# A change to a kernel

A Trainium2 kernel in raw Bass. Each change is traced through the code before it is run; then its result is given, and at the end why.

## The inputs

From the reference program:

~~~python
D_MODEL = 1024
BATCH = 1
SEQ = 1024
DEPTH = 1
DEC_BATCH = 1
DEC_SEQ = 32
PAST_LEN = 256
CHUNK = 64
N_META = 16
A_HEADS = 8
A_KV_HEADS = 2
A_GROUP = A_HEADS // A_KV_HEADS
A_HEAD_DIM = 64
A_Q = A_HEADS * A_HEAD_DIM
A_KV = A_KV_HEADS * A_HEAD_DIM
IDX_HEADS = 8
IDX_DIM = 64
IDX_Q = IDX_HEADS * IDX_DIM
TOPK_MAX = 256
Q_BLOCK = 128
B_HEADS = 4
B_KEY_DIM = 128
B_VAL_DIM = 128
B_KW = B_HEADS * B_KEY_DIM
B_WIDTH = B_HEADS * B_VAL_DIM
REC_BLOCK = 16
D_FF = 2816
ALPHA = (2.0 * DEPTH) ** 0.25
BETA = (8.0 * DEPTH) ** -0.25
LN_EPS = 1e-5
RMS_EPS = 1e-6
NEG_INF = -1e30
IN_SPLIT = (A_Q, A_KV, A_KV, IDX_Q, IDX_DIM, IDX_HEADS, B_KW, B_KW, B_WIDTH, B_WIDTH, D_MODEL, D_MODEL)
IN_TOTAL = A_Q + 2 * A_KV + IDX_Q + IDX_DIM + IDX_HEADS + 2 * B_KW + 2 * B_WIDTH + 2 * D_MODEL
kernel_name = 'hybrid_dsa_hgrn2_streaming_step'
_drawn_inputs = setup_inputs
def setup_inputs(seed: int = 0) -> dict:
    key = jax.random.key(seed)
    ks = iter(jax.random.split(key, 64))
    def nrm(shape, scale=1.0):
        return jax.random.normal(next(ks), shape, jnp.float32) * scale
    din = D_MODEL ** -0.5
    in_scales = (din, din, din * BETA, din, din, din, din, din, din * BETA, din, din, din)
    w_in = jnp.concatenate([nrm((DEPTH, D_MODEL, n), s) for n, s in zip(IN_SPLIT, in_scales)], axis=-1)
    return {
        'x_prompt': nrm((BATCH, SEQ, D_MODEL)),
        'x_sample': nrm((DEC_BATCH, DEC_SEQ, D_MODEL)),
        'cache_k': nrm((DEPTH, DEC_BATCH, PAST_LEN, A_KV_HEADS, A_HEAD_DIM)),
        'cache_v': nrm((DEPTH, DEC_BATCH, PAST_LEN, A_KV_HEADS, A_HEAD_DIM), BETA),
        'cache_kidx': nrm((DEPTH, DEC_BATCH, PAST_LEN, IDX_DIM)),
        'state_hgrn': nrm((DEPTH, DEC_BATCH, B_HEADS, B_KEY_DIM, B_VAL_DIM), 0.5),
        'meta': nrm((N_META, D_MODEL)),
        'ln1_g': 1.0 + nrm((DEPTH, D_MODEL), 0.02),
        'ln1_b': nrm((DEPTH, D_MODEL), 0.02),
        'ffn1_wg': nrm((DEPTH, D_MODEL, D_FF), din),
        'ffn1_wu': nrm((DEPTH, D_MODEL, D_FF), din),
        'ffn1_wd': nrm((DEPTH, D_FF, D_MODEL), (D_FF ** -0.5) * BETA),
        'w_in': w_in,
        'lb_param': nrm((DEPTH + 1, B_KW), 0.1),
        'g_norm': 1.0 + nrm((DEPTH, B_HEADS, B_VAL_DIM), 0.02),
        'w_a_proj': nrm((DEPTH, A_Q, D_MODEL), (A_Q ** -0.5) * BETA),
        'w_b_proj': nrm((DEPTH, B_WIDTH, D_MODEL), (B_WIDTH ** -0.5) * BETA),
        'w_out': nrm((DEPTH, D_MODEL, D_MODEL), din * BETA),
        'ln2_g': 1.0 + nrm((DEPTH, D_MODEL), 0.02),
        'ln2_b': nrm((DEPTH, D_MODEL), 0.02),
        'ffn2_wg': nrm((DEPTH, D_MODEL, D_FF), din),
        'ffn2_wu': nrm((DEPTH, D_MODEL, D_FF), din),
        'ffn2_wd': nrm((DEPTH, D_FF, D_MODEL), (D_FF ** -0.5) * BETA),
        'ln3_g': 1.0 + nrm((DEPTH, D_MODEL), 0.02),
        'ln3_b': nrm((DEPTH, D_MODEL), 0.02),
    }
def setup_inputs(seed=0):
    import zlib
    import numpy as np
    out = dict(_drawn_inputs(seed))
    spreads = {}
    factors = {'cache_k': 5.162,
     'cache_v': 3.524,
     'cache_kidx': 3.097,
     'state_hgrn': 3.796,
     'g_norm': 33.451,
     'ln2_g': 7.743,
     'ln2_b': 16.633,
     'ln3_g': 22.963,
     'ln3_b': 23.809}
    for name, (base, spread) in spreads.items():
        noise = np.random.default_rng([zlib.crc32(name.encode()), seed]).standard_normal(out[name].shape)
        drawn = base * np.exp(spread * noise) if base else spread * noise
        out[name] = __import__('jax').numpy.asarray(drawn.astype(out[name].dtype))
    for name, factor in factors.items():
        out[name] = (out[name] * factor).astype(out[name].dtype)
    return out
~~~

## The kernel

This version passes the check below. Parts that the changes do not touch are left out, as marked.

~~~python
from contextlib import ExitStack
import concourse.bass as bass
from concourse import mybir
F32 = mybir.dt.float32
F32R = mybir.dt.float32r
BF16 = mybir.dt.bfloat16
I32 = mybir.dt.int32
ALU = mybir.AluOpType
ACT = mybir.ActivationFunctionType
AX = mybir.AxisListType
P = 128
D = 1024
KD = D // P
N_META, SEQ, DEC, PAST = 16, 1024, 32, 256
LP = N_META + SEQ
T = LP + DEC
# ... lines 17 to 23 left out
HEADS, DH = 8, 64
QB = 128
NB = SEQ // QB
TOPK = 256
TOPK_S = (PAST + DEC) // 4
NS = PAST + DEC
BH, DK = 4, 128
RB = 80
NRB = LP // RB
# ... lines 33 to 47 left out
class Core:
    def __init__(self, nc):
        self.nc, self.sems = nc, []
    def sem(self, name):
        self.sems.append(self.nc.alloc_semaphore(name=name))
        return self.sems[-1]
# ... lines 54 to 57 left out
    def sb(self, stack, name, shape, dtype=F32):
        return stack.enter_context(self.nc.sbuf_tensor(name, shape, dtype))
    def ps(self, stack, name, shape):
        return stack.enter_context(self.nc.psum_tensor(name, shape, F32))
# ... lines 62 to 130 left out
        sb = lambda n, s: c.sb(st, f"{name}_{n}", s)
        self.gamma, self.beta, self.eps, self.ones = sb("gamma", [P, KD]), sb("beta", [P, KD]), sb("eps", [P, 1]), sb("ones", [P, P])
        self.sd, self.rstd = sb("sd", [P, 358]), sb("rstd", [P, 358])
        self.sq = sb("sq", [P, 2, 2, 358]) if scratch is None else scratch
# ... lines 135 to 216 left out
def ffn(c, dram, name, norm_name=None):
# ... lines 218 to 221 left out
    with ExitStack() as st:
        sb = lambda n, s, d=F32: c.sb(st, f"{name}_{n}", s, d)
        sem = lambda n: c.sem(f"{name}_{n}")
# ... lines 225 to 232 left out
        gate = sb("gate", [P, 2, 358])
# ... lines 234 to 411 left out
def last_norm(c, dram, name):
    nc = c.nc
    NT = len(TT)
    with ExitStack() as st:
        sb = lambda n, s, d=F32: c.sb(st, f"{name}_{n}", s, d)
        sem = lambda n: c.sem(f"{name}_{n}")
# ... lines 418 to 422 left out
        gb_in, eps_set, turned, stat, aggr, sqrt, recip, norm, scaled, shifted = (
# ... lines 424 to 493 left out
class QueryStack:
    def __init__(self, c, name, stack, pairs):
        self.stack, self.pairs = stack, pairs
        self.hi_done, self.lo_done, self.crossed = (c.sem(f"{name}_{n}") for n in ("qhi", "qlo", "qx"))
    def parts(self, n, tile):
        for i, head in enumerate(self.pairs[n]):
            here, there = (slice(0, DH), slice(DH, P)) if i == 0 else (slice(DH, P), slice(0, DH))
            for at, t0, w in QUERY_COLS:
                yield here, there, head, slice(at, at + w), tile[here, t0:t0 + w]
    def heads(self, act, n, tile):
        for here, _, head, cols, q in self.parts(n, tile):
            act.activation(self.stack[here, head, cols], q, ACT.Copy).then_inc(self.hi_done, 1)
    def rests(self, dve, n, tile):
        for i, (here, _, head, cols, q) in enumerate(self.parts(n, tile)):
            dve.wait_ge(self.hi_done, 4 * n + i + 1)
            dve.tensor_tensor(q, q, self.stack[here, head, cols].bitcast(F32), ALU.subtract).then_inc(self.lo_done, 1)
        for i, (_, there, head, cols, q) in enumerate(self.parts(n, tile)):
            dve.wait_ge(self.lo_done, 4 * n + i + 1)
            dve.tensor_copy(self.stack[there, head, cols], q).then_inc(self.crossed, 1)
def product_stacked(pe, out, queries, k_hi, k_lo):
    pe.matmul(out, queries, k_hi, start=True, stop=False)
    return pe.matmul(out, queries, k_lo, start=False, stop=True)
class Projection:
    def __init__(self, c, st, name, w, tiles, banks):
        self.c, self.w, self.tiles, self.banks = c, w.rearrange("(k p) m -> p k m", p=P), tiles, banks
        self.raw = c.sb(st, f"{name}_raw", [P, 2, KD, P])
        self.hi = c.sb(st, f"{name}_hi", [P, 2, KD, P], F32R)
        self.lo = c.sb(st, f"{name}_lo", [P, 2, KD, P], F32R)
        self.ps = [c.ps(st, f"{name}_ps{i}", [P, 512]) for i in range(banks)]
        self.loaded = [c.sem(f"{name}_loaded{i}") for i in range(2)]
        self.hi_done, self.lo_done, self.mm, self.drained = (
            c.sem(f"{name}_{n}") for n in ("hi_done", "lo_done", "mm", "drained"))
# ... lines 526 to 532 left out
    def split_hi(self, act, n):
# ... lines 534 to 536 left out
        act.activation(self.hi[:, n % 2], self.raw[:, n % 2], ACT.Copy).then_inc(self.hi_done, 1)
    def split_lo(self, pool, n):
        pool.wait_ge(self.hi_done, n + 1)
        pool.tensor_tensor(self.lo[:, n % 2], self.raw[:, n % 2], self.hi[:, n % 2].bitcast(F32),
                           ALU.subtract).then_inc(self.lo_done, 1)
# ... lines 542 to 551 left out
    def drain(self, act, n, i, outs, func=ACT.Copy, scale=1.0):
# ... lines 553 to 566 left out
SPILLED = [(col, j, func) for col, m, func in ((C_BI, 4, ACT.Copy), (C_BG, 4, ACT.Silu), (C_GA, 8, ACT.Sigmoid),
                                               (C_GB, 8, ACT.Sigmoid)) for j in range(m)]
SP_BI, SP_BG, SP_GA, SP_GB = 0, 4, 8, 16
def index_and_project(c, dram):
# ... lines 571 to 582 left out
    with ExitStack() as st:
        sb = lambda n, s, d=F32: c.sb(st, f"ix_{n}", s, d)
        sem = lambda n: c.sem(f"ix_{n}")
# ... lines 586 to 588 left out
        ks_t = sb("ks_t", [P, NS])
        ks_hi, ks_lo = sb("ks_hi", [P, NS], F32R), sb("ks_lo", [P, NS], F32R)
        k_hi, k_lo = c.k_hi, c.k_lo
        queries = QueryStack(c, "ix", c.q_stack, [(2 * j, 2 * j + 1) for j in range(4)])
        k_hi_done, k_lo_done, ks_hi_done, ks_lo_done = (sem(n) for n in ("khi", "klo", "kshi", "kslo"))
# ... lines 594 to 604 left out
        ps_s = [c.ps(st, f"ix_ps{i}", [P, 512]) for i in range(3)]
        ki_turned, ki_done, ki_out = sem("ki_turned"), sem("ki_done"), sem("ki_out")
        kidx_in, wi_turned, wi_done, kidx_mm, ks_done, k_crossed = (
            sem(n) for n in ("kidx_in", "wi_mm", "wi", "kidx_mm", "ks", "kx"))
        s_mm, relu_done, acc_done = sem("s_mm"), sem("relu"), sem("acc")
        qs_set, dist_set, d = sem("qs"), sem("dist"), sem("d")
        spilled = [sem(f"spilled{i}") for i in range(3)]
        norm = Norm(c, st, "ln1", ps_s, 4.0 * LN_EPS,
                    scratch[:, 0:4 * 358].rearrange("p (a b t) -> p a b t", a=2, b=2))
        h_out = [sem(f"h_out{i}") for i in range(3)]
# ... lines 615 to 622 left out
        blocks = [(n, b, QB) for n, b in enumerate(range(1, NB))] + [(NB - 1, "s", DEC)]
# ... lines 624 to 626 left out
        with nc.Block() as block:
# ... lines 628 to 647 left out
            def _(pool):
                norm.constants(pool)
                pool.iota(dist[:].bitcast(I32), [[-1, LP]], base=LP - P, channel_multiplier=1).then_inc(dist_set, 1)
# ... lines 651 to 659 left out
            def _(pe):
# ... lines 661 to 688 left out
                pe.wait_ge(queries.crossed, 16)
                pe.wait_ge(k_crossed, 2)
# ... lines 691 to 693 left out
                for n, (b, h, k0, w) in enumerate(units):
                    if n >= 3:
                        pe.wait_ge(relu_done, n - 2)
                    at, hi, lo = (0, ks_hi, ks_lo) if b == "s" else (DEC + QB * b, k_hi, k_lo)
                    product_stacked(pe, ps_s[n % 3][:, 0:w], c.q_stack[:, h, at:at + QB], hi[:, k0:k0 + w],
                                    lo[:, k0:k0 + w]).then_inc(s_mm, 1)
# ... lines 700 to 705 left out
            def _(act):
# ... lines 707 to 721 left out
                for n in range(NI):
# ... lines 723 to 729 left out
                    else:
                        act.activation(k_hi[0:DH], ik, ACT.Copy).then_inc(k_hi_done, 1)
                def drain(n, i):
# ... lines 733 to 735 left out
                    elif m < 8:
                        pr.drain(act, n, i, c.aq[:, m - 4, :], scale=qscale[:, m - 4:m - 3])
                    elif m < 10:
                        pr.drain(act, n, i, c.ak if m == 8 else c.av)
# ... lines 740 to 746 left out
                act.wait_ge(queries.crossed, 16)
                for n, (b, h, k0, w) in enumerate(units):
                    m = DEC if b == "s" else QB
                    act.wait_ge(s_mm, n + 1)
                    if n >= 3:
                        act.wait_ge(acc_done, n - 2)
                    act.activation(relu[0:m, n % 3, 0:w], ps_s[n % 3][0:m, 0:w], ACT.Relu).then_inc(relu_done, 1)
# ... lines 754 to 756 left out
                for n in range(NI + EARLY // 3, NTL):
# ... lines 758 to 764 left out
                    if m >= 0:
                        pr.wait_drained(act, n)
                        act.dma_start(c.spill[m], c.y[:, 5 + m % 3, :]).then_inc(spilled[m % 3], 16)
# ... lines 768 to 770 left out
            def _(dve):
# ... lines 772 to 780 left out
                dve.tensor_copy(ks_t[:, 0:PAST], ps_misc[:, P:3 * P]).then_inc(ks_done, 1)
                pr.wait_drained(dve, NI - 1)
                dve.tensor_copy(ks_t[0:DH, PAST:NS], ik[:, LP:T]).then_inc(ks_done, 1)
                dve.tensor_copy(ks_t[DH:P, PAST:NS], ik[:, LP:T]).then_inc(ks_done, 1)
                dve.wait_ge(k_hi_done, 1)
                dve.tensor_tensor(k_lo[0:DH], ik, k_hi[0:DH].bitcast(F32), ALU.subtract).then_inc(k_lo_done, 1)
                dve.tensor_copy(k_hi[DH:P], k_hi[0:DH]).then_inc(k_crossed, 1)
                dve.wait_ge(k_lo_done, 1)
                dve.tensor_copy(k_lo[DH:P], k_lo[0:DH]).then_inc(k_crossed, 1)
                dve.wait_ge(ks_done, 3)
                dve.tensor_copy(ks_hi[:], ks_t[:]).then_inc(ks_hi_done, 1)
                dve.wait_ge(ks_hi_done, 1)
                dve.tensor_tensor(ks_lo[:], ks_t[:], ks_hi[:].bitcast(F32), ALU.subtract).then_inc(ks_lo_done, 1)
# ... lines 794 to 796 left out
                dve.tensor_scalar(wi[:, 1:NB, :], turned[:, 0:NB - 1, 0:HEADS], scale, None, ALU.mult).then_inc(wi_done, 1)
                dve.tensor_scalar(wi[0:DEC, NB, :], turned[0:DEC, NB - 1, 0:HEADS], scale, None, ALU.mult).then_inc(wi_done, 1)
                dve.wait_ge(ki_turned, 1)
                for t, (t0, n) in enumerate(TT):
                    bank = pr.ps[3] if t < 8 else ps_misc
                    dve.tensor_copy(ki_tok[0:n, t, :], bank[0:n, t % 8 * DH:(t % 8 + 1) * DH]).then_inc(ki_done, 1)
                dve.wait_ge(wi_done, 2)
                for n, (b, h, k0, w) in enumerate(units):
# ... lines 805 to 810 left out
                    else:
                        dve.wait_ge(acc_done, index[(b, h - 1, k0)] + 1)
# ... lines 813 to 860 left out
                with dve.Fori(0, 31) as r:
# ... lines 862 to 873 left out
                    dve.wait_ge(d, r * per + (at + 1 + len(blocks)))
                    dve.tensor_scalar(take[:], cnt[:], TOPK - 0.5, bit_f[:, 0:1], ALU.is_ge, ALU.mult).then_inc(d, 1)
                    dve.wait_ge(d, r * per + (at + 2 + len(blocks)))
# ... lines 877 to 888 left out
                for n, b, rows in blocks:
# ... lines 890 to 892 left out
                    z0 = LP - P - PAST if b == "s" else LP - P - N_META - QB * b
# ... lines 894 to 900 left out
                    step(dve.scalar_tensor_tensor(out=r_, in0=s, scalar=thr[0:rows, n:n + 1], in1=r_,
                                                  op0=ALU.is_lt, op1=ALU.add))
                    settled()
                    step(dve.scalar_tensor_tensor(out=s, in0=r_, scalar=FAR, in1=dist[0:rows, z0:z0 + keys],
                                                  op0=ALU.mult, op1=ALU.add))
                    settled()
# ... lines 907 to 916 stand in the diff
            att.append(("V", n - 1))
            if (n - 1) % HEADS == 1 and n > HEADS:
                att.append(("X", (n - 1) // HEADS - 1))
    att.append(("X", att_blocks - 1))
    rec = [("g", h) for h in range(BH)] + [("e", q) for q in range(2 * 4 * BH)] + [("G", 0)]
# ... lines 922 to 924 left out
    rec += [("n", h) for h in range(BH)]
    out, done = [], 0
    for i, part in enumerate(att):
        out.append(part)
        share = (i + 1) / len(att) * 1.12
        while done < len(rec) and (done + 1) / len(rec) <= share:
            out.append(rec[done])
            done += 1
    return out + rec[done:]
def mixers(c, dram):
    nc = c.nc
    NT = len(TT)
    blocks = []
# ... lines 938 to 947 left out
    order = pass_order(len(blocks), NRT)
    piece_at, turn_at = {}, {}
    n_piece = n_turn = 0
    for what, n in order:
        if what == "S":
            piece_at[n] = n_piece
            n_piece += len(pieces(blocks[units[n][0]][2]))
        elif what == "T":
            tiles = (blocks[units[n][0]][2] + P - 1) // P
            turn_at["T", n] = n_turn
            n_turn += (tiles + 3) // 4
        elif what == "X":
            turn_at["X", n] = n_turn
            n_turn += 1
    fx, vals, rq = c.y[:, 0:4, :], c.y[:, 4:8, :], c.rq
    def token_span(m):
        return (m * RB, RB) if m < NRB else (LP, DEC)
    with ExitStack() as st:
        sb = lambda n, s, d=F32: c.sb(st, f"mx_{n}", s, d)
        sem = lambda n: c.sem(f"mx_{n}")
# ... lines 968 to 973 stand in the diff
        total, inv = sb("total", [P, 2, HEADS]), sb("inv", [P, HEADS])
        o_tok = sb("o_tok", [P, HEADS * DH])
        ps_s = [c.ps(st, f"mx_s{i}", [P, 512]) for i in range(2)]
        ps_t = [c.ps(st, f"mx_t{i}", [P, 512]) for i in range(2)]
        ps_o = c.ps(st, "mx_o", [P, 512])
        cache_in, kv_out = sem("cache"), sem("kv_out")
# ... lines 980 to 991 stand in the diff
        causal = sb("causal", [RB, BH, RB])
        state = sb("state", [P, 2, BH * DK])
        grown_state, sample_state = sb("gstate", [P, BH * DK]), sb("sstate", [P, BH * DK])
        ps_kv, ps_ao, ps_u = (c.ps(st, f"mx_r{n}", [P, 512]) for n in ("kv", "ao", "u"))
        ps_n = (ps_ao, ps_kv, ps_u)
        vals_in, gate_in, lb_in, st_in, st_out, cst = (sem(n) for n in ("vals", "gate", "lb", "st_in", "st_out", "cst"))
        diff_done, sig_done, ln_done, rest_done, d, scanned, grown, scaled, g_done = (
            sem(n) for n in ("diff", "sig", "ln", "rest", "d", "scan", "grown", "scaled", "g"))
        turned, ktok_done, vtok_done, att_mm, att_done, out_mm, out_done, st_mm, sum_done, st_done = (
            sem(n) for n in ("rturn", "rk", "rv", "amm", "att", "omm", "out", "smm", "sum", "state"))
        sq_done, r_mm, rms_done, rinv_done, on_done, gated, bounded = (
            sem(n) for n in ("sq", "r_mm", "rms", "rinv", "on", "gated", "bounded"))
        quarters = [(h, q * (T // 4)) for h in range(BH) for q in range(4)]
        NQ = len(quarters)
        prep = []
        for src, dst in ((c.ak, k_tok), (c.av, v_tok)):
            prep += [(src[:, t0:t0 + n], dst[0:n, t, :], n) for t, (t0, n) in enumerate(TT)]
        prep += [(c.av[:, LP:T], cv_tok[0:DEC, 2, :], DEC)]
        prep += [(ck_tok[:, n, :], ks_t[:, n * P:(n + 1) * P], P) for n in range(2)]
        def per_block(t):
            return t[:, 0:LP].rearrange("p (n t) -> p n t", t=RB)
        def by_head(t):
            return t.rearrange("p (h x) -> p h x", h=BH)
        with nc.Block() as block:
            @block.sync
            def _(sp):
                for r in range(2):
                    sp.dma_start(lbp[:, r, :], dram["lb_param"][r].rearrange("(h k) -> k h", k=DK),
                                 allow_slow_non_contiguous=True).then_inc(lb_in, 16)
                sp.dma_start(ck_tok[:], dram["cache_k"].rearrange("(n p) m -> p n m", p=P)).then_inc(cache_in, 16)
# ... lines 1022 to 1032 stand in the diff
                sp.dma_start(dram["new_state_s"].rearrange("h k v -> k h v"), by_head(state[:, NRT % 2])).then_inc(st_out, 16)
                sp.wait_ge(st_out, 32)
                sp.wait_ge(kv_out, n_out)
            @block.gpsimd
            def _(pool):
                pool.memset(keep[:], 1.0).then_inc(cst, 1)
# ... lines 1039 to 1043 left out
                pool.memset(keep[:, LP:LP + 1], 0.0).then_inc(cst, 1)
                pool.affine_select(out=causal[:], in_=causal[:], compare_op=ALU.is_ge, fill=0.0, base=0,
                                   pattern=[[0, BH], [1, RB]], channel_multiplier=-1).then_inc(cst, 1)
                def square(h):
                    for i, (t0, w) in enumerate(CHUNKS):
                        if h >= 1:
                            pool.wait_ge(r_mm, 3 * h + i - 2)
                        pool.tensor_tensor(sq[:, i, 0:w], rq[:, h, t0:t0 + w], rq[:, h, t0:t0 + w], ALU.mult).then_inc(sq_done, 1)
                pool.wait_ge(out_done, NRT)
                pool.wait_ge(gate_in, 32)
                square(0)
                for h in range(BH):
                    if h + 1 < BH:
                        square(h + 1)
                    for i, (t0, w) in enumerate(CHUNKS):
                        out = rq[:, h, t0:t0 + w]
                        pool.wait_ge(on_done, 3 * h + i + 1)
                        pool.tensor_tensor(out, out, gate[:, h, t0:t0 + w], ALU.mult).then_inc(gated, 1)
            @block.tensor
            def _(pe):
                pe.wait_ge(cache_in, 32)
                for m, (src, dst, rows) in enumerate(prep):
                    if m >= 2:
# ... lines 1067 to 1083 stand in the diff
                    pe.wait_ge(exp_done, n + 1)
                    tiles = (keys + P - 1) // P
                    for j, k in enumerate(range(0, tiles, 4)):
                        x = turn_at["T", n] + j
                        if x >= 2:
                            pe.wait_ge(t_done, x - 1)
                        for i in range(k, min(k + 4, tiles)):
                            r = min(P, keys - i * P)
                            mm = pe.transpose(ps_t[x % 2][0:r, (i - k) * QB:(i - k) * QB + m],
                                              prob[0:m, n % (LOOK + 1), i * P:i * P + r], c.ident[0:m, 0:m])
                        mm.then_inc(t_mm, 1)
                def values(n):
                    b, h = units[n]
                    q0, m, keys, prompt, _ = blocks[b]
# ... lines 1098 to 1100 left out
                    vt = v_tok if prompt else cv_tok
                    kv = slice(DH * (h // 4), DH * (h // 4) + DH)
# ... lines 1103 to 1117 left out
                for what, n in order:
# ... lines 1119 to 1126 left out
                    elif what in "kv":
                        t0, w = token_span(n)
                        if what == "k":
                            pe.wait_ge(scaled, 2 * NQ)
# ... lines 1131 to 1155 left out
                    elif what == "o":
# ... lines 1157 to 1160 left out
                        src = state[:, n % 2] if n < NRB else sample_state
                        for h in range(BH):
                            head = slice(h * DK, (h + 1) * DK)
                            out = ps_ao[:, h * w:(h + 1) * w]
                            pe.matmul(out, src[:, head], rq[:, h, t0:t0 + w], start=True, stop=False)
                            mm = pe.matmul(out, rv_tok[0:w, n % 2, head], att[0:w, n % 2, h * w:(h + 1) * w],
                                           start=False, stop=True)
                        mm.then_inc(out_mm, 1)
                    elif what == "n":
# ... lines 1170 to 1172 left out
                            pe.wait_ge(sum_done, NRT)
                        for i, (t0, w) in enumerate(CHUNKS):
                            pe.wait_ge(sq_done, 3 * n + i + 1)
                            if n >= 1:
                                pe.wait_ge(rms_done, 3 * n + i - 2)
# ... lines 1178 to 1183 stand in the diff
                    act.activation(kk[:, h, :], fx[:, h, :], ACT.Sigmoid, scale=-1.0).then_inc(sig_done, 1)
                act.wait_ge(sig_done, 1 + BH)
                for h in range(BH):
                    act.activation(fx[:, h, :], fx[:, h, :], ACT.Sigmoid).then_inc(sig_done, 1)
                act.wait_ge(sig_done, 1 + 2 * BH)
                act.wait_ge(rest_done, 1)
                for h in range(BH):
                    act.activation(fx[:, h, :], fx[:, h, :], ACT.Ln, scale=rest[:, h:h + 1],
                                   bias=lb[:, h:h + 1]).then_inc(ln_done, 1)
                def softmax(n):
                    b, h = units[n]
                    m, keys = blocks[b][1], blocks[b][2]
# ... lines 1196 to 1198 left out
                    act.activation(prob[0:m, n % (LOOK + 1), 0:keys], prob[0:m, n % (LOOK + 1), 0:keys], ACT.Exp, bias=bias[0:m, n % 2:n % 2 + 1],
                                   scale=2.0 ** -(h + 1), accum_out=total[0:m, b % 2, h:h + 1]).then_inc(exp_done, 1)
                def keep_turned(n):
                    b, h = units[n]
                    m, keys = blocks[b][1], blocks[b][2]
                    tiles = (keys + P - 1) // P
                    for j, k in enumerate(range(0, tiles, 4)):
# ... lines 1206 to 1210 left out
                        full = min(cnt, keys // P - k)
                        if full:
                            ins = act.activation(prob_t[:, n % 2, k:k + full, 0:m],
                                                 ps_t[x % 2][:, 0:full * QB].rearrange("p (k q) -> p k q", q=QB)[:, :, 0:m], ACT.Copy)
                        if full < cnt:
# ... lines 1216 to 1223 stand in the diff
                    elif what == "X":
                        q0, m = blocks[n][0:2]
                        x = turn_at["X", n]
                        act.wait_ge(t_mm, x + 1)
                        act.activation(c.aq[:, :, q0:q0 + m], ps_t[x % 2][:].rearrange("p (j q) -> p j q", j=4)[:, :, 0:m],
                                       ACT.Copy).then_inc(t_done, 1)
                    elif what == "e":
                        h, t0 = quarters[n % NQ]
                        act.wait_ge(scanned, h + 1)
                        if n >= 2:
                            act.wait_ge(scaled, n - 1)
                        act.activation(grow[:, n % 2, :], fx[:, h, t0:t0 + T // 4], ACT.Exp,
                                       scale=1.0 if n < NQ else -1.0).then_inc(grown, 1)
                    elif what == "G":
                        act.wait_ge(g_done, 1)
                        act.activation(g[:], g[:], ACT.Exp).then_inc(g_done, 1)
                    elif what in "kv":
                        t0, w = token_span(n)
                        act.wait_ge(turned, 2 * n + (1 if what == "k" else 2))
# ... lines 1243 to 1245 left out
                        dst, done = (rk_tok, ktok_done) if what == "k" else (rv_tok, vtok_done)
                        act.activation(dst[0:w, n % 2, :], ps_kv[0:w, :], ACT.Copy).then_inc(done, 1)
                    elif what == "n":
                        for i, (t0, w) in enumerate(CHUNKS):
# ... lines 1250 to 1252 left out
                            act.activation(rms[:, i, 0:w], ps_n[i][:, 0:w], ACT.Sqrt, bias=eps[:]).then_inc(rms_done, 1)
            @block.vector
            def _(dve):
                dve.wait_ge(lb_in, 32)
                dve.tensor_tensor(lbp[:, 2, :], lbp[:, 0, :], lbp[:, 1, :], ALU.subtract).then_inc(diff_done, 1)
                for m, (src, dst, rows) in enumerate(prep):
# ... lines 1259 to 1264 stand in the diff
                dve.wait_ge(cst, 7)
                def sums(h):
                    base = 7 * h
                    dve.wait_ge(sig_done, 2 + h)
                    dve.tensor_scalar(kk[:, h, :], kk[:, h, :], rest[:, h:h + 1], None, ALU.mult).then_inc(d, 1)
                    dve.wait_ge(ln_done, h + 1)
                    dve.tensor_tensor_scan(fx[:, h, :], keep[:], fx[:, h, :], 0.0, ALU.mult, ALU.add).then_inc(d, 1)
                    dve.wait_ge(d, base + 2)
                    rows = per_block(fx[:, h, :])
                    for out, a, b in ((b_mid, RB // 2, LP + DEC // 2), (b_end, RB - 1, T - 1)):
                        dve.tensor_copy(out[:, h, 0:NRB], rows[:, :, a]).then_inc(d, 1)
                        dve.tensor_copy(out[:, h, NRB:NRT], fx[:, h, b:b + 1]).then_inc(d, 1)
                    dve.wait_ge(d, base + 6)
                    dve.tensor_scalar(fx[:, h, LP:T], fx[:, h, LP:T], b_mid[:, h, NRB:NRT], None, ALU.subtract).then_inc(d, 1)
                    dve.wait_ge(d, base + 7)
                    dve.tensor_tensor(rows, rows, b_mid[:, h, 0:NRB].unsqueeze(2).broadcast_to([P, NRB, RB]),
                                      ALU.subtract).then_inc(scanned, 1)
                    if h == BH - 1:
                        base = 7 * BH
                        dve.tensor_tensor(g[:, :, 0:NRT], b_end[:], b_mid[:], ALU.subtract).then_inc(d, 1)
# ... lines 1285 to 1289 left out
                def peaks(n):
                    b, h = units[n]
                    q0, m, keys, _, far = blocks[b]
                    parts = pieces(keys)
                    if n > LOOK:
                        dve.wait_ge(t_mm, turn_at["T", n - LOOK - 1] + ((keys_tiles(n - LOOK - 1) + 3) // 4))
                    if n >= 2:
                        dve.wait_ge(bias_done, n - 1)
                    for i, (k0, w) in enumerate(parts):
                        x = piece_at[n] + i
                        dve.wait_ge(s_mm, x + 1)
                        dve.tensor_tensor_reduce(prob[0:m, n % (LOOK + 1), k0:k0 + w], ps_s[x % 2][0:m, 0:w], far[:, k0:k0 + w], 1.0,
                                                 -3.0e38, ALU.subtract, ALU.max, peak[0:m, n % 2, i:i + 1]).then_inc(peak_done, 1)
                    dve.wait_ge(peak_done, piece_at[n] + len(parts))
# ... lines 1304 to 1307 left out
                def keys_tiles(n):
                    return (blocks[units[n][0]][2] + P - 1) // P
                def outputs(b):
                    q0, m = blocks[b][0:2]
                    dve.wait_ge(o_mm, (b + 1) * HEADS)
                    if b >= 1:
                        dve.wait_ge(otok_done, b)
                    dve.reciprocal(inv[0:m, :], total[0:m, b % 2, :]).then_inc(inv_done, 1)
                    dve.wait_ge(inv_done, b + 1)
                    if b >= 1:
                        dve.wait_ge(t_mm, turn_at["X", b - 1] + 1)
                    dve.tensor_tensor(o_tok[0:m, :].rearrange("p (h d) -> p h d", h=HEADS),
# ... lines 1320 to 1326 stand in the diff
                    elif what == "g":
                        sums(n)
                    elif what == "e":
                        h, t0 = quarters[n % NQ]
                        dve.wait_ge(grown, n + 1)
                        dst = (rq if n < NQ else kk)[:, h, t0:t0 + T // 4]
                        dve.tensor_tensor(dst, dst, grow[:, n % 2, :], ALU.mult).then_inc(scaled, 1)
                    elif what == "G":
                        dve.wait_ge(g_done, 2)
                        dve.wait_ge(st_in, 16)
                        dve.tensor_tensor(by_head(sample_state[:]), by_head(sample_state[:]),
                                          g[:, :, NRT:NRT + 1].broadcast_to([P, BH, DK]), ALU.mult).then_inc(st_done, 1)
                    elif what == "a":
# ... lines 1340 to 1343 left out
                        dst = att[0:w, n % 2, 0:BH * w]
                        dve.tensor_scalar(dst, ps_ao[0:w, 0:BH * w], 1e30, -1e30, ALU.min, ALU.max).then_inc(bounded, 1)
                        dve.wait_ge(bounded, n + 1)
                        dve.tensor_tensor(dst.rearrange("p (h t) -> p h t", h=BH), dst.rearrange("p (h t) -> p h t", h=BH),
                                          causal[0:w, :, 0:w], ALU.mult).then_inc(att_done, 1)
                    elif what == "u":
# ... lines 1350 to 1356 left out
                        dve.tensor_tensor(by_head(state[:, 1 - n % 2]), by_head(grown_state[:]),
                                          g[:, :, n:n + 1].broadcast_to([P, BH, DK]), ALU.mult).then_inc(st_done, 1)
                    elif what == "o":
                        t0, w = token_span(n)
                        dve.wait_ge(out_mm, n + 1)
                        dve.tensor_copy(rq[:, :, t0:t0 + w], by_head(ps_ao[:, 0:BH * w])).then_inc(out_done, 1)
                    elif what == "n":
                        dve.wait_ge(gate_in, 32)
                        for i, (t0, w) in enumerate(CHUNKS):
                            out = rq[:, n, t0:t0 + w]
                            dve.wait_ge(rms_done, 3 * n + i + 1)
                            dve.reciprocal(rms[:, i, 0:w], rms[:, i, 0:w]).then_inc(rinv_done, 1)
# ... lines 1369 to 1371 left out
def mixer_output(c, dram):
# ... lines 1373 to 1376 left out
    with ExitStack() as st:
        sb = lambda n, s, d=F32: c.sb(st, f"mo_{n}", s, d)
        sem = lambda n: c.sem(f"mo_{n}")
# ... lines 1380 to 1388 left out
        up_in, dn_in, sig_in = (sem(n) for n in ("up_in", "dn_in", "sig_in"))
        y_in = sem("y_in")
        x_hi_done, x_lo_done, up_hi_done, up_lo_done, dn_hi_done, dn_lo_done = (
            sem(n) for n in ("xhi", "xlo", "uphi", "uplo", "dnhi", "dnlo"))
        up_mm, mul_done, sum_done, mhi_done, mix_done, dn_mm, y_done = (
            sem(n) for n in ("up_mm", "mul", "sum", "mhi", "mix", "dn_mm", "y"))
        with nc.Block() as block:
            @block.sync
            def _(sp):
                for t in range(KD):
                    if t >= 1:
                        sp.wait_ge(up_lo_done, t)
                    for src, at in ((wa, 0), (wb, 4)):
                        sp.dma_start(up_raw[:, at:at + 4, :], src[:, :, t * P:(t + 1) * P]).then_inc(up_in, 16)
# ... lines 1403 to 1407 left out
                    sp.dma_start(sig[:, 0, :], c.spill[SP_GA + t]).then_inc(sig_in, 16)
                    sp.dma_start(sig[:, 1, :], c.spill[SP_GB + t]).then_inc(sig_in, 16)
# ... lines 1410 to 1412 left out
            def _(act):
                def split_up(t):
# ... lines 1415 to 1417 left out
                    act.activation(up_hi[:, t % 2], up_raw[:], ACT.Copy).then_inc(up_hi_done, 1)
                def split_down(t):
# ... lines 1420 to 1422 left out
                    act.activation(dn_hi[:, t % 2], dn_raw[:], ACT.Copy).then_inc(dn_hi_done, 1)
                for n, (t0, w) in enumerate(CHUNKS):
                    for g in range(2):
                        act.activation(x_hi[:, g, :, t0:t0 + w], outs[g][:, :, t0:t0 + w], ACT.Copy).then_inc(x_hi_done, 1)
# ... lines 1427 to 1436 left out
            def _(pool):
                def rest_up(t):
                    pool.wait_ge(up_hi_done, t + 1)
                    pool.tensor_tensor(up_lo[:, t % 2], up_raw[:], up_hi[:, t % 2].bitcast(F32),
                                       ALU.subtract).then_inc(up_lo_done, 1)
                def rest_down(t):
                    pool.wait_ge(dn_hi_done, t + 1)
                    pool.tensor_tensor(dn_lo[:, t % 2], dn_raw[:], dn_hi[:, t % 2].bitcast(F32),
                                       ALU.subtract).then_inc(dn_lo_done, 1)
# ... lines 1446 to 1482 left out
            def _(dve):
                def mix(t, n):
# ... lines 1485 to 1500 left out
                    dve.tensor_tensor(mix_lo[:, t % 2, t0:t0 + w], pa[:, 0:w], mix_hi[:, t % 2, t0:t0 + w].bitcast(F32),
                                      ALU.subtract).then_inc(mix_done, 1)
                for n, (t0, w) in enumerate(CHUNKS):
                    for g in range(2):
                        dve.wait_ge(x_hi_done, 2 * n + g + 1)
                        dve.tensor_tensor(x_lo[:, g, :, t0:t0 + w], outs[g][:, :, t0:t0 + w],
                                          x_hi[:, g, :, t0:t0 + w].bitcast(F32), ALU.subtract).then_inc(x_lo_done, 1)
# ... lines 1508 to 1524 left out
def build(nc, dram):
    c = Core(nc)
    c.spill = nc.dram_tensor("spill", (len(SPILLED), P, T), F32, kind="Internal").ap()
# ... lines 1528 to 1543 left out
            c.k_hi, c.k_lo = c.sb(early, "k_hi", [P, T], F32R), c.sb(early, "k_lo", [P, T], F32R)
        with ExitStack() as mixer:
            c.aq = c.sb(mixer, "aq", [P, 4, T])
            c.rq = c.sb(mixer, "rq", [P, 4, T])
            with ExitStack() as inner:
                c.ak, c.av = c.sb(inner, "ak", [P, T]), c.sb(inner, "av", [P, T])
# ... lines 1550 to 1587 left out
~~~

## The check

Each version is built for the chip and then run in the instruction-level simulator with its race detector on. The run must end, and the outputs must be finite and agree with the reference within bounds. A version can fail by a data race, a semaphore race, a deadlock, NaN or inf, wrong values, a read of memory that it has not written, or a refusal by the build. The simulator fills memory that was never written with NaN and refuses most reads of bytes that still belong to an earlier tile.

## Change 1, to the kernel above

~~~diff
--- before.py
+++ after.py
@@ -907,10 +907,12 @@
 LOOK = 2
 def pass_order(att_blocks, n_rec):
     units = att_blocks * HEADS
-    att = [("S", n) for n in range(LOOK)]
+    att = [("Q", 0)] + [("S", n) for n in range(LOOK)]
     for n in range(units + 1):
         if n + LOOK < units:
             att.append(("S", n + LOOK))
+            if (n + LOOK) % HEADS == 3 and (n + LOOK) // HEADS + 1 < att_blocks:
+                att.append(("Q", (n + LOOK) // HEADS + 1))
         if n < units:
             att.append(("T", n))
         if n >= 1:
@@ -968,6 +970,12 @@
         k_tok, v_tok = sb("k_tok", [P, NT, P]), sb("v_tok", [P, NT, P])
         ck_tok, cv_tok = sb("ck_tok", [P, 2, P]), sb("cv_tok", [P, 3, P])
         ks_t = sb("ks_t", [P, NS])
+        stack = sb("stack", [P, 2, HEADS, QB], F32R)
+        k_hi, k_lo = sb("k_hi", [P, 2, LP], F32R), sb("k_lo", [P, 2, LP], F32R)
+        ks_hi, ks_lo = sb("ks_hi", [P, 2, NS], F32R), sb("ks_lo", [P, 2, NS], F32R)
+        halves = (slice(0, DH), slice(DH, P))
+        qhi_done, qlo_done, crossed, khi_done, klo_done, k_crossed = (
+            sem(n) for n in ("qhi", "qlo", "qx", "khi", "klo", "kx"))
         prob = sb("prob", [P, LOOK + 1, LP])
         prob_t = sb("prob_t", [P, 2, NT, QB])
         peak, peak_s, bias = sb("peak", [P, 2, 3]), sb("peak_s", [P, 2, 3]), sb("bias", [P, 2])
@@ -980,12 +988,13 @@
         kv_mm, kv_done, s_mm, peak_done, bias_done, exp_done, t_mm, t_done, o_mm, inv_done, otok_done = (
             sem(n) for n in ("kv_mm", "kv", "s_mm", "peak", "bias", "exp", "t_mm", "t", "o_mm", "inv", "otok"))
         kk = sb("kk", [P, BH, T])
-        gate = sb("gate", [P, BH, T])
+        gate = fx
         lbp, lb, rest = sb("lbp", [P, 3, BH]), sb("lb", [P, BH]), sb("rest", [P, BH])
         gn, eps, ones = sb("gn", [P, BH]), sb("eps", [P, 1]), sb("ones", [P, P])
         keep = sb("keep", [P, T], BF16)
         grow = sb("grow", [P, 2, T // 4])
-        sq, rms = sb("sq", [P, 3, 358]), sb("rms", [P, 3, 358])
+        sq, rms = (c.y[:, k:k + 2, :].rearrange("p a t -> p (a t)")[:, 0:3 * 358].rearrange("p (n t) -> p n t", n=3)
+                   for k in (4, 6))
         b_mid, b_end, g = sb("bmid", [P, BH, NRT]), sb("bend", [P, BH, NRT]), sb("g", [P, BH, NRT + 1])
         rk_tok, rv_tok = sb("rk_tok", [RB, 2, BH * DK]), sb("rv_tok", [RB, 2, BH * DK])
         att = sb("att", [RB, 2, BH * RB])
@@ -1022,11 +1031,12 @@
                 sp.dma_start(cv_tok[:, 0:2, :], dram["cache_v"].rearrange("(n p) m -> p n m", p=P)).then_inc(cache_in, 16)
                 sp.dma_start(by_head(sample_state[:]), dram["state_hgrn"].rearrange("h k v -> k h v")).then_inc(st_in, 16)
                 sp.dma_start(vals, c.spill[SP_BI:SP_BI + 4].rearrange("n p t -> p n t")).then_inc(vals_in, 16)
-                sp.dma_start(gate[:], c.spill[SP_BG:SP_BG + 4].rearrange("n p t -> p n t")).then_inc(gate_in, 16)
                 sp.dma_start(gn[:], dram["g_norm"].rearrange("h v -> v h"), allow_slow_non_contiguous=True).then_inc(gate_in, 16)
                 sp.wait_ge(kv_done, len(prep))
                 n_out = store_rows(sp, k_tok, dram["new_k_p"], dram["new_k_s"], kv_out)
                 n_out += store_rows(sp, v_tok, dram["new_v_p"], dram["new_v_s"], kv_out)
+                sp.wait_ge(scaled, 2 * NQ)
+                sp.dma_start(gate, c.spill[SP_BG:SP_BG + 4].rearrange("n p t -> p n t")).then_inc(gate_in, 16)
                 sp.wait_ge(st_done, NRB + 1)
                 sp.dma_start(dram["new_state_p"].rearrange("h k v -> k h v"), by_head(state[:, NRB % 2])).then_inc(st_out, 16)
                 sp.wait_ge(st_done, NRT + 1)
@@ -1067,17 +1077,19 @@
                         pe.wait_ge(kv_done, m - 1)
                     pe.transpose(ps_t[m % 2][0:rows, 0:P], src, c.ident[:]).then_inc(kv_mm, 1)
                 pe.wait_ge(kv_done, len(prep) + 1)
+                pe.wait_ge(k_crossed, 8)
                 def scores(n):
                     b, h = units[n]
                     q0, m, keys, prompt, _ = blocks[b]
-                    half = slice(DH * (h // 4), DH * (h // 4) + DH)
-                    kt = c.ak if prompt else ks_t
+                    hi, lo = (k_hi, k_lo) if prompt else (ks_hi, ks_lo)
+                    if h == 0:
+                        pe.wait_ge(crossed, 2 * b + 2)
                     for i, (k0, w) in enumerate(pieces(keys)):
                         x = piece_at[n] + i
                         if x >= 2:
                             pe.wait_ge(peak_done, x - 1)
-                        pe.matmul(ps_s[x % 2][0:m, 0:w], c.aq[half, h % 4, q0:q0 + m], kt[half, k0:k0 + w],
-                                  start=True, stop=True).then_inc(s_mm, 1)
+                        product_stacked(pe, ps_s[x % 2][:, 0:w], stack[:, b % 2, h, :], hi[:, h // 4, k0:k0 + w],
+                                        lo[:, h // 4, k0:k0 + w]).then_inc(s_mm, 1)
                 def turn(n):
                     b, h = units[n]
                     m, keys = blocks[b][1], blocks[b][2]
@@ -1178,6 +1190,16 @@
                             pe.matmul(ps_n[i][:, 0:w], ones[:], sq[:, i, 0:w], start=True, stop=True).then_inc(r_mm, 1)
             @block.scalar
             def _(act):
+                def make_stack(b):
+                    q0, m = blocks[b][0:2]
+                    if b >= 2:
+                        act.wait_ge(s_mm, piece_at[HEADS * (b - 1)])
+                    for g_ in range(2):
+                        act.activation(stack[halves[g_], b % 2, 4 * g_:4 * g_ + 4, 0:m], c.aq[halves[g_], :, q0:q0 + m],
+                                       ACT.Copy).then_inc(qhi_done, 1)
+                for g_ in range(2):
+                    act.activation(k_hi[halves[g_], g_, :], c.ak[halves[g_], 0:LP], ACT.Copy).then_inc(khi_done, 1)
+                make_stack(0)
                 act.wait_ge(diff_done, 1)
                 act.activation(lb[:], lbp[:, 2, :], ACT.Sigmoid).then_inc(sig_done, 1)
                 for h in range(BH):
@@ -1216,8 +1238,13 @@
                             r = keys - (k + full) * P
                             ins = act.activation(prob_t[0:r, n % 2, k + full, 0:m], ps_t[x % 2][0:r, full * QB:full * QB + m], ACT.Copy)
                         ins.then_inc(t_done, 1)
+                act.wait_ge(kv_done, len(prep) + 1)
+                for g_ in range(2):
+                    act.activation(ks_hi[halves[g_], g_, :], ks_t[halves[g_], :], ACT.Copy).then_inc(khi_done, 1)
                 for what, n in order:
-                    if what == "S":
+                    if what == "Q" and n >= 1:
+                        make_stack(n)
+                    elif what == "S":
                         softmax(n)
                     elif what == "T":
                         keep_turned(n)
@@ -1259,6 +1286,28 @@
                     dve.wait_ge(kv_mm, m + 1)
                     dve.tensor_copy(dst, ps_t[m % 2][0:rows, 0:P]).then_inc(kv_done, 1)
                 dve.tensor_copy(ks_t[:, PAST:NS], c.ak[:, LP:T]).then_inc(kv_done, 1)
+                def stack_rests(b):
+                    q0, m = blocks[b][0:2]
+                    for g_ in range(2):
+                        q = c.aq[halves[g_], :, q0:q0 + m]
+                        dve.wait_ge(qhi_done, 2 * b + g_ + 1)
+                        dve.tensor_tensor(q, q, stack[halves[g_], b % 2, 4 * g_:4 * g_ + 4, 0:m].bitcast(F32),
+                                          ALU.subtract).then_inc(qlo_done, 1)
+                    for g_ in range(2):
+                        dve.wait_ge(qlo_done, 2 * b + g_ + 1)
+                        dve.tensor_copy(stack[halves[1 - g_], b % 2, 4 * g_:4 * g_ + 4, 0:m],
+                                        c.aq[halves[g_], :, q0:q0 + m]).then_inc(crossed, 1)
+                stack_rests(0)
+                for x, (src, hi, lo) in enumerate(((c.ak[:, 0:LP], k_hi, k_lo), (ks_t[:], ks_hi, ks_lo))):
+                    if x == 1:
+                        dve.wait_ge(kv_done, len(prep) + 1)
+                    for g_ in range(2):
+                        here, there = halves[g_], halves[1 - g_]
+                        dve.wait_ge(khi_done, 2 * x + g_ + 1)
+                        dve.tensor_tensor(lo[here, g_, :], src[here], hi[here, g_, :].bitcast(F32), ALU.subtract).then_inc(klo_done, 1)
+                        dve.tensor_copy(hi[there, g_, :], hi[here, g_, :]).then_inc(k_crossed, 1)
+                        dve.wait_ge(klo_done, 2 * x + g_ + 1)
+                        dve.tensor_copy(lo[there, g_, :], lo[here, g_, :]).then_inc(k_crossed, 1)
                 dve.wait_ge(sig_done, 1)
                 dve.tensor_scalar(rest[:], lb[:], -1.0, 1.0, ALU.mult, ALU.add).then_inc(rest_done, 1)
                 dve.wait_ge(rest_done, 1)
@@ -1320,7 +1369,9 @@
                                       ps_o[0:m, :].rearrange("p (h d) -> p h d", h=HEADS),
                                       inv[0:m, :].unsqueeze(2).broadcast_to([m, HEADS, DH]), ALU.mult).then_inc(otok_done, 1)
                 for what, n in order:
-                    if what == "S":
+                    if what == "Q" and n >= 1:
+                        stack_rests(n)
+                    elif what == "S":
                         peaks(n)
                     elif what == "V" and n % HEADS == HEADS - 1:
                         outputs(n // HEADS)
~~~

### Trace

**Step 1. The hunks in order.**
- `pass_order`: adds `("Q", 0)` at the head, and `("Q", b+1)` after unit `8b+3`'s "S".
- Buffers: adds `stack`, `k_hi`, `k_lo`, `ks_hi`, `ks_lo` and six semaphores.
- `gate` becomes `fx`; `sq` and `rms` become views of `c.y` rows 4–5 and 6–7.
- Sync: the gate load moves behind `scaled >= 2 * NQ`.
- Tensor: waits `k_crossed >= 8`; `scores` uses `product_stacked` over `stack` and full `ps_s` partitions.
- Scalar: adds `make_stack`, the `k_hi` heads before `diff_done`, the `ks_hi` heads just before the order loop, and a "Q" branch.
- Vector: adds `stack_rests`, the k rests before `rest`, and a "Q" branch.

**Step 2. Space.** New bytes per partition: `stack` 2·8·128·4 = 8192; `k_hi` and `k_lo` 2·1040·4 = 8320 each; `ks_hi` and `ks_lo` 2·288·4 = 2304 each. That is 29440. Removed: `gate` 4·1072·4 = 17152, and `sq` and `rms` 3·358·4 = 4296 each, together 25744. Growth is 3696. The full total cannot be formed, because many allocations are left out, so no finding rests on it.

**Step 3. Does the gate load overwrite live `fx`?** The last readers of `fx` are the "e" exponentials on Scalar, `n` = 0..31, each counted by `grown`. Vector waits `grown >= n + 1` before `.then_inc(scaled, 1)`. `2 * NQ` = 32, so `scaled >= 32` covers all of them, and also the earlier Vector scans and copies through `scanned`. Users of `gate` wait `gate_in >= 32`, which needs both the `gn` load and the gate load in full. The alias holds.

**Step 4. Do `sq` and `rms` overwrite live `vals`?** `vals` is `c.y[:, 4:8, :]`, read by the "v" turns. Pool writes `sq` only after `pool.wait_ge(out_done, NRT)`. Each output product reads `rv_tok`, the drained "v" turn, so the last `out_done` follows the last read of `vals`. `rms` is written after `r_mm`, later still. 3·358 = 1074 fits in 2·1072 = 2144. Closed, apart from the left-out waits in lines 1250–1252.

**Step 5. Stack reuse.** For b = 2, Scalar waits `s_mm >= piece_at[8]`. The "S" entries run in unit order, so `piece_at[8]` equals the number of pieces in block 0, the last user of slot 0. For b = 3 it is `piece_at[16]`, covering blocks 0 and 1. The last block follows the same formula. Vector's crossing copies follow `qlo_done`, which follows `qhi_done`, so they come after that wait too.

**Step 6. Semaphore counts.** `crossed` rises twice per block, and `pe.wait_ge(crossed, 2 * b + 2)` asks for 2, 4, and so on. `k_crossed` rises by 2 for each half, with two halves and two sources: 8, as waited. `khi_done` rises to 2 from `k_hi` and to 4 from `ks_hi`; Vector waits 1, 2 for `x == 0` and 3, 4 for `x == 1`. Each semaphore has one incrementing engine. The numbers agree, so the remaining question is whether the increments can be reached.

**Step 7. Scalar's opening sequence.** In program order:
1. The `k_hi` heads bring `khi_done` to 2; `c.ak` is present from the start.
2. `make_stack(0)` has no wait, because b < 2, and brings `qhi_done` to 2.
3. `act.wait_ge(diff_done, 1)` is met by Vector's early subtraction.
4. The `lb`, `kk` and `fx` sigmoids run, each group waiting only on `sig_done`.
5. `act.wait_ge(rest_done, 1)`, then the `Ln` activations.
6. The definitions of `softmax` and `keep_turned` emit nothing.
7. Only now come `act.wait_ge(kv_done, len(prep) + 1)` and the two `ks_hi` heads, which bring `khi_done` to 3 and 4.

So `khi_done = 3` lies behind `rest_done >= 1` on Scalar.

**Step 8. Vector's opening sequence.** Vector increments `diff_done`, drains the `prep` turns, and copies the tail of `ks_t`, giving `kv_done = len(prep) + 1`. `stack_rests(0)` waits `qhi_done` 1 and 2, both available. The k loop at `x == 0` waits `khi_done` 1 and 2, both available, and gives `k_crossed = 4`.

At `x == 1` the `kv_done` wait passes. Then, for `g_ == 0`, `dve.wait_ge(khi_done, 2 * x + g_ + 1)` asks for 3.

Which Vector instruction raises `rest_done`? It is `dve.tensor_scalar(rest[:], lb[:], -1.0, 1.0, ALU.mult, ALU.add).then_inc(rest_done, 1)`, and it stands after this whole loop.

**Step 9. Can anything break the circle?** Scalar waits `rest_done >= 1`, which Vector supplies after its k loop. Vector waits `khi_done >= 3`, which Scalar supplies after that wait. Both waits sit in each engine's single instruction stream. The PSUM page of the Trainium skill states that the ScalarE and VectorE queues are strict FIFO, so neither later instruction can overtake its wait.

Both semaphores are created inside `mixers`. `khi_done` is raised only by the four Scalar activations. The printed lines raise `rest_done` at the one Vector instruction. The left-out Pool lines 1039–1043 stand among constant memsets, and no printed line lets Pool produce `rest`. The circle does not depend on timing or data.

**Step 10. What else stops with it.** `k_crossed` stays at 4, so the tensor engine waits at `pe.wait_ge(k_crossed, 8)`. Sync finishes its first loads and row stores, then waits on `scaled >= 32`. Pool, after its constants, waits on `out_done`. None of the three supplies either missing increment.

**Step 11. Remaining places.** Would "Q" itself deadlock in the steady state? Scalar's "Q" waits on earlier "S" products, Vector's on Scalar's, and the tensor engine's `h == 0` on Vector's; all point backward in the shared order. `("Q", 0)` matches no printed branch.

Operands: the subtractions take both inputs from the same half, so their start quadrants agree as the VectorE page requires. The halves hold (q_hi, q_lo) against k_hi in both halves and then k_lo, which is the full split product.

One doubt stays open. A block with m < 128 fills `stack[..., 0:m]` only, while `scores` reads all 128 columns. If such a block were first in its slot, columns never written would be read. The block list in lines 938–947 is left out, so this is unsettled. It would come later in any case, since no score product gets past `k_crossed >= 8`.

**Step 12. Weighing.** The certain fault is the cycle between `rest_done` on Scalar and `khi_done >= 3` on Vector. It is met before any score product, on every schedule. The partial-block read is only possible and unreachable. The space growth is small and undecidable from the print. The forecast is a deadlock at the start of `mixers`.

Verdict before the run: it deadlocks (chance of passing: 3 in 100).

### Result

The version deadlocked.

~~~text
DeadlockException: Deadlock detected!
simulate(): machine quiescent with 24 timeline(s) still parked — deadlock:
  core 0 I-10201: parked on SemWait { wait: SyncWait { sync_type: semaphore, id: 128, ant_name: Some("mx_rest"), wait_mode: sem_ge_imm, wait_value: Some(1), wait_reg: None }, receive_overhead_ns: 8 }
  core 0 I-11160: parked on SemWait { wait: SyncWait { sync_type: semaphore, id: 103, ant_name: Some("mx_khi"), wait_mode: sem_ge_imm, wait_value: Some(3), wait_reg: None }, receive_overhead_ns: 7 }
[cut]
~~~

## Trying a fix

Step 9 found this cycle: Scalar's `I-10201` is parked on `mx_rest >= 1`, and Vector's `I-11160` on `mx_khi >= 3`, whose producer stands later on Scalar. The message is cut after these two. A repair must issue the `ks_hi` heads before Scalar's `rest_done` wait, with their `kv_done` wait kept.

~~~diff
--- before.py
+++ after.py
@@ -1201,4 +1201,7 @@
                     act.activation(k_hi[halves[g_], g_, :], c.ak[halves[g_], 0:LP], ACT.Copy).then_inc(khi_done, 1)
                 make_stack(0)
+                act.wait_ge(kv_done, len(prep) + 1)
+                for g_ in range(2):
+                    act.activation(ks_hi[halves[g_], g_, :], ks_t[halves[g_], :], ACT.Copy).then_inc(khi_done, 1)
                 act.wait_ge(diff_done, 1)
                 act.activation(lb[:], lbp[:, 2, :], ACT.Sigmoid).then_inc(sig_done, 1)
@@ -1239,7 +1242,4 @@
                             ins = act.activation(prob_t[0:r, n % 2, k + full, 0:m], ps_t[x % 2][0:r, full * QB:full * QB + m], ACT.Copy)
                         ins.then_inc(t_done, 1)
-                act.wait_ge(kv_done, len(prep) + 1)
-                for g_ in range(2):
-                    act.activation(ks_hi[halves[g_], g_, :], ks_t[halves[g_], :], ACT.Copy).then_inc(khi_done, 1)
                 for what, n in order:
                     if what == "Q" and n >= 1:
~~~

Vector reaches `kv_done = len(prep) + 1` with only the tensor engine's turns ahead of it, so the moved wait needs nothing later from Scalar. `khi_done` then reaches 4, Vector leaves its k loop and raises `rest_done`. Counts and space stay the same. The hidden risk is `scores` reading all 128 columns of `stack` when a short block has written only `0:m`; that makes a second failure quite possible. Chance of passing: 66 in 100.

The patched version passed the check.

The pass confirms that the reordered `ks_hi` heads break the cycle, a cure, though the patched version was not run on a chip. The cause's "must" is false: raising `rest_done` before Vector's k loop would do as well. The forecast's "only the tensor engine's turns" is false too: `lb_in` and `cache_in` also come first. Given up is the overlap of Scalar's sigmoids with the `prep` turns.

## Why change 1 failed

The rule comes from code and page: a wait cannot be met by an instruction queued behind one that depends on it. With the strict FIFO queues of step 9, a chip would hang too.

Before the change, Vector's only wait between the `ks_t` tail copy and `rest` was `sig_done >= 1`. Scalar raised that after `diff_done`, which Vector had already raised, so nothing on that path pointed forward.

The trace in hindsight. Steps 7 to 9 decided it: the two waits in the message are exactly the two followed there.

One false detail, harmless to the finding: step 7 says the sigmoids run with "each group waiting only on `sig_done`". The `lb` sigmoid follows `diff_done >= 1`, the `kk` group has no wait of its own, and only the `fx` group waits on `sig_done`, for 1 + 4 = 5.

Recounted and right: 29440 − 25744 = 3696 bytes, 2 · 16 = 32 for `scaled`, 8 for `k_crossed`.

Step 4 partly rested on left-out waits. Step 11's doubt about columns beyond `m` rested on the left-out block list. The patched version keeps the same `stack` lines and full-width products and passed, so no such read made the check fail; whether a short block comes first in its slot stays unprinted. The pass also settles step 2's space.

To carry over. When a preparation loop is inserted on one in-order engine ahead of an existing increment, check that no semaphore value it awaits is raised only after a wait for that increment, whichever engine raises it and whether it waits directly or through another engine. Do this for each trip of the loop, since here the first trip was satisfiable and the second was not.
